# A change to a kernel

A Trainium2 kernel in raw Bass. Each change is traced through the code before it is run; then its result is given, and at the end why.

## The inputs

From the reference program:

~~~python
D_MODEL = 1024
BATCH = 1
SEQ = 256
DEPTH = 2
N_MIXERS = 2
ROPE_THETA = 500000.0
ROT_DIM = 16
Q_BLOCK = 128
NORM_EPS = 1e-6
NEG_INF = -1e30
DA_HEAD_DIM = 64
DA_V_DIM = 2 * DA_HEAD_DIM
DA_HEADS = D_MODEL // DA_V_DIM
NSA_HEAD_DIM = 64
NSA_HEADS = D_MODEL // NSA_HEAD_DIM
NSA_KV_GROUPS = 2
NSA_HEADS_PER_GROUP = NSA_HEADS // NSA_KV_GROUPS
NSA_CMP_BLOCK = 32
NSA_CMP_STRIDE = 16
NSA_CMP_HIDDEN = 4 * NSA_HEAD_DIM
NSA_SEL_BLOCK = 64
NSA_TOP_N = 16
NSA_WINDOW = 512
NSA_FORCE = 1e4
NSA_IN_DIM = NSA_HEADS * NSA_HEAD_DIM + 6 * NSA_KV_GROUPS * NSA_HEAD_DIM + 3 * NSA_HEADS
MOE_GROUPS = 4
MOE_EXPERTS_PER_GROUP = 8
MOE_EXPERTS = MOE_GROUPS * MOE_EXPERTS_PER_GROUP
MOE_TOP_K = 2
MOE_HIDDEN = D_MODEL // 4
GRID_W = 64
ROPE_THETA_2 = 10000.0
EPS = 1e-6
PLE_DIM = 256
MLA_HEADS = 8
MLA_Q_LORA = 256
MLA_KV_LORA = 128
MLA_NOPE = 64
MLA_ROPE = 32
MLA_V = 64
GLA_HEADS = 4
GLA_DK = 64
GLA_DV = 128
GLA_GATE_RANK = 16
GLA_GATE_NORM = 16.0
GLA_CHUNK = 64
def setup_inputs(seed=0):
    out = dict(first_inputs(seed))
    for name, value in second_inputs(seed + 1).items():
        if name != "x":
            out[name + "_2"] = value
    return out
def setup_inputs(seed=0):
    import zlib
    import numpy as np
    out = dict(_drawn_inputs(seed))
    spreads = {}
    factors = {'diff_lambda': 6.576,
     'diff_subln_g': 3.99,
     'nsa_cmp_pos': 8.0,
     'nsa_cmp_b1': 8.0,
     'moe_b_group': 8.0,
     'moe_b_expert': 6.658,
     'mla_q_norm_2': 8.0,
     'mla_kv_norm_2': 8.0,
     'gla_gate_w_fwd_2': 4.258,
     'gla_gate_b_fwd_2': 8.0,
     'gla_gate_w_bwd_2': 4.289,
     'gla_gate_b_bwd_2': 8.0,
     'gla_norm_2': 8.0,
     'gqa_q_norm_2': 8.0,
     'gqa_k_norm_2': 8.0,
     'ple_gate_b_2': 8.0}
    for name, (base, spread) in spreads.items():
        noise = np.random.default_rng([zlib.crc32(name.encode()), seed]).standard_normal(out[name].shape)
        drawn = base * np.exp(spread * noise) if base else spread * noise
        out[name] = __import__('jax').numpy.asarray(drawn.astype(out[name].dtype))
    for name, factor in factors.items():
        out[name] = (out[name] * factor).astype(out[name].dtype)
    return out
~~~

## The kernel

This version passes the check below. Parts that the changes do not touch are left out, as marked.

~~~python
import itertools
import math
from contextlib import ExitStack
import numpy as np
import concourse.bass as bass
from concourse import mybir
F32 = mybir.dt.float32
BF16 = mybir.dt.bfloat16
I32 = mybir.dt.int32
U32 = mybir.dt.uint32
ALU = mybir.AluOpType
ACT = mybir.ActivationFunctionType
AX = mybir.AxisListType.X
P = 128
T = 256
TT = T // P
D = 1024
C = D // P
# ... lines 19 to 29 left out
BLK = 32
E1_BLOCKS = (TOPK * T + E1 * (BLK - 1)) // BLK + 1
E1_GROUPS = E1_BLOCKS // 4
E1_FIXED = (0, 8, 16, 24)
E1_LATER = E1_GROUPS - 1
# ... lines 35 to 40 left out
def _layout():
    at = 0
    for name, n in (("ident", P), ("ones", P), ("mean", P), ("before", P), ("inv_freq", 1),
                    ("ones64", P), ("rot64", P), ("rot_mla", P), ("tri_f", P), ("tri_b", P), ("iota", P), ("slots", 3 * P), ("rot16", P),
                    ("slot_col", E1_GROUPS), ("spill", E1), ("first", E1), ("bump", E1), ("limits", T // BLK), ("pair", E1_GROUPS // 2),
# ... lines 46 to 59 left out
def shape_constants():
    c = np.zeros((P, N_CONST), np.float32)
    def put(name, a):
        at, n = CONST[name]
        c[:a.shape[0], at:at + n] = a
    def rotation(size, base, half, parts):
        r = np.zeros((P, P), np.float32)
        for b in range(base, parts, size):
            for i in range(half):
                r[b + half + i, b + i] = -1.0
                r[b + i, b + half + i] = 1.0
        return r
    i = np.arange(P)
    put("ident", np.eye(P, dtype=np.float32))
    put("ones", np.ones((P, P), np.float32))
    put("mean", np.full((P, P), 1.0 / D, np.float32))
    put("ones64", (i[:, None] // 64 == i[None, :] // 64).astype(np.float32))
    put("rot16", rotation(64, 0, ROT_DIM // 2, P))
    put("rot64", rotation(64, 0, 32, P))
    put("rot_mla", rotation(64, 64, 16, P))
    put("before", (i[:, None] < i[None, :]).astype(np.float32))
    same = i[:, None] // 64 == i[None, :] // 64
    put("tri_f", (same & (i[:, None] <= i[None, :])).astype(np.float32))
    put("tri_b", (same & (i[:, None] >= i[None, :])).astype(np.float32))
# ... lines 84 to 90 stand in the diff
    put("bump", np.broadcast_to(np.where(own < 0, BLK, 0).astype(np.float32), (P, E1)))
    put("first", np.broadcast_to(np.where(own < 0, -BLK, BLK * (E1_AWAY + own)).astype(np.float32), (P, E1)))
    put("spill", np.broadcast_to(np.where(own < 0, 0, -BLK - BLK * (E1_AWAY + own)).astype(np.float32), (P, E1)))
    limits = np.broadcast_to((BLK * np.arange(T // BLK)).astype(np.float32), (E1, T // BLK)).copy()
    limits[list(E1_FIXED), 0] = 2 * T
    put("limits", limits)
    put("pair", np.broadcast_to((2 * BLK * np.arange(E1_GROUPS // 2)).astype(np.float32), (P, E1_GROUPS // 2)))
    t = np.arange(T)
    def axial(rot_dim):
        row, col = (t // 64).astype(np.float32), (t % 64).astype(np.float32)
        axis = rot_dim // 2
        inv = (np.float32(10000.0) ** (-np.arange(0, axis, 2, dtype=np.float32) / np.float32(axis))).astype(np.float32)
        ang = np.concatenate([row[:, None] * inv, col[:, None] * inv], axis=-1)
        return np.cos(ang).astype(np.float32).T, np.sin(ang).astype(np.float32).T
    cos, sin = axial(32)
    cm, sm = np.ones((96, T), np.float32), np.zeros((96, T), np.float32)
    cm[64:96], sm[64:96] = np.tile(cos, (2, 1)), np.tile(sin, (2, 1))
    put("cos_m", cm)
    put("sin_m", sm)
    cos, sin = axial(64)
    put("cos_g", np.tile(cos, (4, 1)))
    put("sin_g", np.tile(sin, (4, 1)))
    put("eighth", (np.arange(48)[None, :] - 16 == i[:, None] // 8).astype(np.float32))
    put("mod8", (np.arange(C)[None, :] == i[:, None] % 8).astype(np.float32))
    put("fold", (i[:, None] % 32 == np.arange(2 * NCMP)[None, :]).astype(np.float32))
    end = np.arange(NCMP) * 16 + 31
    put("cmp_ok", np.concatenate([(end[None, :] <= (i + P * tt)[:, None]) for tt in range(TT)], 1).astype(np.float32))
    put("cmp_bd", ((i[:, None] % 32 // 16 == np.arange(2)[None, :]) & (i[:, None] % 16 < NCMP)).astype(np.float32))
    inv = (np.float32(500000.0) ** (-np.arange(0, ROT_DIM, 2, dtype=np.float32) / np.float32(ROT_DIM))).astype(np.float32)
    put("inv_freq", np.where(i % 64 < ROT_DIM, inv[i % 8], 0.0).astype(np.float32)[:, None])
    return c
def program(nc, A, out):
    ctx = ExitStack()
    with ctx:
        sems = {}
        def S(name):
            if name not in sems:
                sems[name] = ctx.enter_context(nc.semaphore(name))
            return sems[name]
        def sb(name, shape, dt=F32):
            return ctx.enter_context(nc.sbuf_tensor(name, shape, dt))
        ps = ctx.enter_context(nc.psum_tensor("ps", [P, 8, 512], F32))
# ... lines 133 to 156 left out
        st = sb("st", [P, T])
# ... lines 158 to 164 left out
        Lw = sb("Lw", [P, 4, TT])
        affL = sb("affL", [P, 2, TT, E2 + 4])
        Dp = sb("Dp", [P, TT, 2 * P])
        Dg, DAg = Dp[:, :, 0:P], Dp[:, :, P:2 * P]
        Cgb = pn[:, :].rearrange("p (b t) -> p b t", b=2)
        Cg = Cgb[:, 0, :]
        Lp = sb("Lp", [P, 2, TT, E1_GROUPS // 2])
# ... lines 172 to 178 left out
        def K(name, parts=P):
            at, n = CONST[name]
            return cst[0:parts, at:at + n]
# ... lines 182 to 184 left out
        h_tokk = oT[:, :, :].rearrange("p c t -> p (c t)").rearrange("p (a k q) -> p a k q", a=TT, k=C)
        xpair = [vt[:, :].rearrange("p (k s) -> p k s", k=C),
# ... lines 187 to 197 left out
        const4 = CONST["slots"][0], CONST["cos_m"][0]
# ... lines 199 to 224 left out
        R1, at = {}, 0
# ... lines 226 to 296 left out
        n_slot[0] += 12 * E1_GROUPS
# ... lines 298 to 303 left out
        def twice(dst):
            return [(lambda b, g=g: ps[64 * g:64 * g + 64, b, 0:T], dst[64 * half:64 * half + 64, g, :])
                    for g in range(2) for half in range(2)]
# ... lines 307 to 328 left out
        for t in range(2):
            for half in range(2):
                def f(w, bank, t=t, half=half):
                    return [[(ps[32 * (j % 4):32 * (j % 4) + 32, bank, 0:256], blk[:, t, 8 * half + j, :], w[:, j, :],
                              j < 4, j >= 4) for j in range(8)]]
                job(A["nsa_cmp_w1"][0, t, 1024 * half:1024 * half + 1024, :], 8, 256, f,
                    copy_to((lambda b: ps[:, b, 0:256], hpart[:, t, half, :])), need=("blk_ready", 1))
        def f(w, bank):
            gk = [[(ps[64 * half:64 * half + 64, bank, 0:30], w[:, m, 0:64], gh[:, m, :]) for m in range(2)]
                  for half in range(2)]
# ... lines 339 to 357 left out
        n_slot[0] += 12 * E1_GROUPS
# ... lines 359 to 398 left out
        for tt in range(TT):
# ... lines 400 to 410 left out
        def ple_gate_jobs(layer, pairs):
            for s in pairs:
                def ev(bank, s=s):
                    for a in range(2):
                        c0 = T * (2 * s + a)
                        last = nc.scalar.activation(vt[:, c0:c0 + T], ps[:, bank, T * a:T * a + T], ACT.Sigmoid,
                                                    bias=col("ple_gate_b_2", 8 * layer + 2 * s + a))
# ... lines 418 to 434 left out
        def last_bank(pair):
            return (pair + 3) % 4
# ... lines 437 to 495 left out
        def gathered_gain(m, k):
            if m < 2:
                return turned1[:, 0, k:k + 1], turned1[:, 1, k:k + 1]
            return turned2[:, 0, m - 2, k:k + 1], turned2[:, 1, m - 2, k:k + 1]
# ... lines 500 to 563 left out
        def step(kind, pairs, rows, first=True, last=True, out=None, scale=64 ** -0.5, coef=None, cmp=None):
            steps.append(dict(kind=kind, pairs=pairs, rows=rows, first=first, last=last, out=out, scale=scale,
# ... lines 566 to 575 left out
        for c in range(4):
            step("mla", [(qT[0:96, h, :], kT[0:96, h, :], [vm[:, tt, h, :] for tt in range(TT)])
                         for h in (2 * c, 2 * c + 1)], half_rows, out=oT[:, c, :], scale=96 ** -0.5)
# ... lines 579 to 584 left out
        for k, xs in st_span.items():
            for x in xs:
# ... lines 587 to 590 left out
        for k, xs in st_span.items():
            for i, x in enumerate(xs):
# ... lines 593 to 608 left out
        def stat(x, what):
            a = ("max", "bias", "sum", "coef").index(what)
            return mx[:, x["n"] % 2, 4 * a:4 * a + 4]
        at = [flat(qT)[:, 1024 * d:1024 * d + 1024].rearrange("p (a n) -> p a n", a=8) for d in range(2)]
# ... lines 613 to 622 left out
        gdec = [misc[:, 16 + 16 * d:32 + 16 * d].rearrange("p (a n) -> p a n", a=2) for d in range(2)]
        def rtv(first, n, parts=P, **kw):
            v = rt[0:parts, first:first + n]
            return v.rearrange("p (a n) -> p a n", **kw) if kw else v
        rt_lg = rtv(0, 72, a=TT)
        rt_g8, rt_m8, rt_oh4 = rtv(72, 16, a=TT), rtv(88, 16, a=TT), rtv(104, 8, a=TT)
        rt_le, rt_L = rtv(112, 64, a=TT), rtv(304, 64, a=TT)
        rt_oh = rt[:, 176:304].rearrange("p (b a n) -> p b a n", b=2, a=TT)
        rt_c, rt_e, rt_t8 = rtv(432, 20), rtv(452, 8), rtv(460, 8, 32)
        rt_t8b = rtv(1072, 16)
        rt_nblk, rt_nblkB, rt_base, rt_cmp = rtv(468, 1, 32), rtv(470, P, 32), rtv(600, 35), rtv(640, E1_PLACES, 32)
        rt_rank, rt_over, rt_at = rtv(820, 64, a=TT), rtv(884, 32), rtv(980, 64, a=TT)
        rt_selT, rt_m8e = rtv(700, T, E2), rtv(960, 8, E2)
# ... lines 636 to 645 stand in the diff
            for tt in range(TT):
                sp.dma_start(sq[:, 1024 * tt:1024 * tt + 1024], A["x"][0, P * tt:P * tt + P, :]).then_inc(S("x_in"), 16)
            def load(n, dst, src, wait=True):
                if n >= RING:
                    sp.wait_ge(S("slot_used"), n - RING + 1)
                sp.dma_start(dst, src).then_inc(S(f"slot{n % RING}"), 16)
            def load_ada(parts):
                for p in parts:
                    for j in range(4):
                        n, c0 = ada_slot(p, j), 1024 * (p % 6)
                        load(n, ada_view(n),
                             A["ada_w"][p // 6][256 * j:256 * j + 256, c0:c0 + 1024].rearrange("(k p) n -> p k n", p=P))
            n_late = [0]
# ... lines 659 to 685 left out
            def load_experts1(m):
# ... lines 687 to 689 left out
                def fixed(s):
# ... lines 691 to 701 left out
                for s in range(12):
                    fixed(s)
                sp.wait_ge(S("ids_ready"), m + 1)
                for g in range(1, E1_GROUPS):
# ... lines 706 to 777 left out
        def _(pe):
# ... lines 779 to 783 left out
            def project(js):
                for j in js:
# ... lines 786 to 806 left out
                    after(j)
# ... lines 808 to 818 left out
            def after(j):
                while rope_next[0] < r_end and ropes[rope_next[0]][7][0] == "job" and \
                        ropes[rope_next[0]][7][1] < j and rope_next[0] < rope_limit[0]:
                    rope(rope_next[0])
                    rope_next[0] += 1
# ... lines 824 to 941 left out
            def ada_columns(xs, banks):
                pe.wait_ge(S("ada_evac"), 1 + xs[-1] + 1)
                for i, x in enumerate(xs):
# ... lines 945 to 948 left out
            def attention(name):
                xs = st_span[name]
# ... lines 951 to 1013 left out
                scores(xs[0])
                scores(xs[1])
                for i, x in enumerate(xs):
                    if i + 2 < len(xs):
                        scores(xs[i + 2])
# ... lines 1019 to 1027 left out
                    if i >= 1:
                        values(xs[i - 1])
                        if i - 1 in ada:
                            ada_other(ADA_X[name] + ada.index(i - 1))
                values(xs[-1])
# ... lines 1033 to 1074 left out
                    last = tr(ps[:, 5, 128 + 16 * tt:144 + 16 * tt], rt_selT[:, P * tt:P * tt + P], k=E2)
                last.then_inc(S("sel_mm"), 1)
                rank_of(rt_sel(E2), E2, m).then_inc(S("rank_mm"), 1)
                idle_products(4, 1)
            def gather():
                for k in range(C):
                    for tt in range(TT):
                        last = mmul(ps[:, 4 + k // 4, P * (k % 4):P * (k % 4) + P], h_tokk[:, tt, k, :],
                                    Dg[:, tt, :], start=(tt == 0), stop=(tt == 1))
                    if k % 4 == 3:
                        last.then_inc(S("xg_mm"), 1)
            def experts1(m):
                n0, ff, g0, x0 = slot_moe[m], E1_FF, E1_GROUPS * m, E1_HALVES * m
# ... lines 1088 to 1103 stand in the diff
                        w = [slot_of(g, 4 * a + j) for j in range(4)]
                        for k in range(C):
                            if g == 0 and a == 0 and k == 4:
                                pe.wait_ge(S("e1_xg_ready"), x0 + 2)
                            for j in range(4):
                                last = mmul(ps[32 * j:32 * j + 32, a, 0:ff], xs[:, k, s0 + 32 * j:s0 + 32 * j + 32],
                                            w[j][:, ff * k:ff * k + ff], start=(k == 0), stop=(k == C - 1))
                                if k == C - 1:
                                    last.then_inc(S("slot_used"), 1)
                def scatter(g):
                    pe.wait_ge(S("e1_C"), g0 + g + 1)
                    for h in range(2):
                        pe.wait_ge(S(f"e1_Y{h}"), g0 + g + 1)
                        for c in range(4 * h, 4 * h + 4):
# ... lines 1118 to 1124 stand in the diff
                        last = tr(ps[:, 6, P * c:P * c + P], hid[:, c:ff:2])
                    last.then_inc(S("e1_hT_mm"), 1)
                def down(g):
                    pe.wait_ge(S("e1_hidT"), g0 + g + 1)
                    w = [slot_of(g, 8 + j) for j in range(4)]
                    for c in range(2):
                        for h in range(2):
                            for j in range(4):
                                last = mmul(ps[32 * j:32 * j + 32, 6 + h, :], hidT[:, c, 32 * j:32 * j + 32],
                                            w[j][:, D * c + 512 * h:D * c + 512 * h + 512],
                                            start=(c == 0), stop=(c == 1))
# ... lines 1136 to 1144 stand in the diff
                        pe.wait_ge(S("Lw_ready"), m + 1)
                        for a in range(4):
                            for tt in range(TT):
                                o0 = T * (a % 2) + P * tt
# ... lines 1149 to 1163 stand in the diff
                    if i == 0 and s in GUESTS:
                        g = GUESTS.index(s)
                        pe.wait_ge(S(f"guest{g}"), 16 * len(guests[g]) * (l + 1))
                        return [v for x in guests[g] for v in halves(x)]
                    slot_in(e2_slot[l, i, s])
                    return halves(ring[:, e2_slot[l, i, s] % RING, :])
                def gate_up(i):
                    for kk in range(4):
                        if kk % 2 == 0:
                            pe.wait_ge(S("xg_ready"), 2 * (E2_GROUPS * l + i) + kk // 2 + 1)
                        for a in range(2):
                            s = 8 * kk + 4 * a
                            w = [slot_of(i, s + j) for j in range(4)]
# ... lines 1177 to 1267 left out
            def gla_updates():
                await_need(pe, ("job", ev_gv[1]))
                pe.wait_ge(S("at_ready"), 2)
                for d in range(2):
                    for h in range(4):
                        c, half = h // 2, h % 2
                        for n in range(4):
                            tk = slice(64 * (n % 2), 64 * (n % 2) + 64)
                            last = mmul(ps[64 * half:64 * half + 64, gla_u(d, n),
# ... lines 1277 to 1343 left out
            for t in range(2):
                for m in range(2):
                    for half in range(2):
                        last = mmul(ps[:, 6, 32 * (2 * t + m):32 * (2 * t + m) + 30], hpart[:, t, half, P * m:P * m + P],
                                    K("fold"), start=(half == 0), stop=(half == 1))
# ... lines 1349 to 1413 left out
        def _(act):
            func = nc.scalar.activation
            chain = [0]
            def link(ins):
                chain[0] += 1
                ins.then_inc(S("act_chain"), 1)
                act.wait_ge(S("act_chain"), chain[0])
# ... lines 1421 to 1433 left out
            def std(n):
                act.wait_ge(S("sq_mm"), plain(n) + 1)
                func(st[:, :], ps[:, 2, 0:T], ACT.Sqrt, bias=eps_col, scale=1.0 / D).then_inc(S("std_ready"), 1)
            def gain(n):
# ... lines 1438 to 1440 left out
                for c in range(GAIN_ACT):
                    if c % 2 == 0:
                        act.wait_ge(S("xn_ready"), 4 * scaled(n) + c // 2 + 1)
                    by, add = gain_of(n, c)
                    if add is None:
                        last = func(dst[:, c, :], dst[:, c, :], ACT.Copy, scale=by)
                    else:
                        last = func(dst[:, c, :], dst[:, c, :], ACT.Identity, scale=by, bias=add)
# ... lines 1449 to 1462 left out
            def pn_roots(b):
                act.wait_ge(S("pn_mm"), pn_batch[b][-1] + 1)
                for size in sorted({pns[i][2] for i in pn_batch[b]}):
# ... lines 1466 to 1468 left out
                    last = func(pn[:, cols], ps[:, 7, cols], ACT.Sqrt, bias=eps_col, scale=1.0 / size)
# ... lines 1470 to 1474 left out
            def attention(name):
                xs = st_span[name]
                ada = ADA_STEP.get(name, ())
                def exps(x):
# ... lines 1479 to 1482 left out
                    for tt, cols in enumerate([slice(0, P), slice(P, P + T)] if x["causal"] else
                                              [slice(0, T), slice(T, 2 * T)]):
                        for u in range(2):
                            a = 2 * tt + u
                            last = func(p[:, u, cols], ps[:, b + u, cols], ACT.Exp, bias=stat(x, "bias")[:, a:a + 1],
                                        scale=x["scale"], accum_out=stat(x, "sum")[:, a:a + 1])
# ... lines 1489 to 1497 left out
                        last = func(pt[:, :, 0:384], ps[:, 6:8, 0:384], ACT.Copy)
                    else:
                        last = func(pt, ps[:, 6:8, :], ACT.Copy)
                    last.then_inc(S("pt_ready"), 1)
                def after(i):
                    if i in ada:
                        x = ADA_X[name] + ada.index(i)
                        ada_row(x, o_user["ada", x] % 2)
                for i, x in enumerate(xs):
                    exps(x)
                    if name == "nsa" and i == 1:
                        act.wait_ge(S("pct_mm"), 1)
                        func(PcT.rearrange("p g t -> p (g t)"), ps[:, o_user["pc"] % 2, :], ACT.Copy)\
# ... lines 1511 to 1519 stand in the diff
                if tt == 0:
                    act.wait_ge(S("tok_mm"), 2 * m + 2)
                    act.wait_ge(S("rstd_ready"), m + 1)
                rows = h_tokk[:, tt].rearrange("p k q -> p q k"), psf(tok_bank(tt), 2).rearrange("p (q k) -> p q k", k=C)
                if m < 2:
                    last = func(*rows, ACT.Copy, scale=rstd[:, tt:tt + 1])
                else:
                    last = func(*rows, ACT.Identity, scale=rstd[:, tt:tt + 1], bias=away[:, tt:tt + 1])
                if tt == 1:
                    last.then_inc(S("tok_ready"), 1)
            def root(m):
                func(misc[:, 54:55], eps_col, ACT.Sqrt)
                act.wait_ge(S("max_ready"), 2 * m + 1)
                func(rstd, mean_var[:, :, 1], ACT.Sqrt, bias=eps_col).then_inc(S("sum_ready"), 1)
                func(misc[:, 57:58], eps_col, ACT.Exp)
            def route1(m):
                root(m)
                act.wait_ge(S("max_ready"), 2 * m + 2)
                for tt in range(TT):
                    last = func(rt_e[:, 4 * tt:4 * tt + 4], rt_lg[:, tt, 0:4], ACT.Exp, bias=rt_c[:, tt:tt + 1],
# ... lines 1540 to 1544 left out
                tokens(m, 1)
                ada_row(ADA_ROUTER[m], 0)
            def route2(m):
                root(m)
                evacuate(span[f"value{m - 2}"][0:1])
                act.wait_ge(S("max_ready"), 2 * m + 2)
                for tt in range(TT):
                    last = func(affL[:, 0, tt, 0:E2], rt_lg[:, tt, 0:E2], ACT.Exp, bias=rt_c[:, tt:tt + 1],
                                accum_out=rt_c[:, 2 + tt:3 + tt])
                last.then_inc(S("sum_ready"), 1)
                evacuate(span[f"value{m - 2}"][1:3])
                tokens(m, 0)
                tokens(m, 1)
# ... lines 1558 to 1581 stand in the diff
            def experts2(m):
                l = m - 2
                def gathered(n):
                    for h in range(2):
                        act.wait_ge(S("xg_mm"), 2 * n - 1 + h)
                        for c in range(4):
                            by, add = gathered_gain(m, 4 * h + c)
                            last = func(xg[:, 4 * h + c, :], ps[:, 4 + h, P * c:P * c + P], ACT.Identity,
                                        scale=by, bias=add)
                        last.then_inc(S("xg_ready"), 1)
                gathered(E2_GROUPS * l + 1)
                for i in range(E2_GROUPS):
                    n = E2_GROUPS * l + i + 1
# ... lines 1595 to 1603 left out
                    if i + 1 < E2_GROUPS:
                        gathered(n + 1)
# ... lines 1606 to 1608 left out
            def gla_gates():
# ... lines 1610 to 1612 left out
                func(lnb[0], lnb[0], ACT.Exp, scale=-1.0)
                link(func(lnb[1], lnb[1], ACT.Exp, scale=-1.0))
                for d in range(2):
                    func(lnb[d], lnb[d], ACT.Ln, bias=1.0).then_inc(S("ln_ready"), 1)
            def gla_decays():
                for d in range(2):
                    act.wait_ge(S("cum_mm"), d + 1)
                    func(gE[d][0], ps[:, 6 + d, :], ACT.Exp, scale=1.0 / 16.0)
                    func(gE[d][1], ps[:, 6 + d, :], ACT.Exp, scale=-1.0 / 16.0).then_inc(S("e_ready"), 1)
                for d in range(2):
                    act.wait_ge(S("diff_ready"), d + 1)
                    func(gE[d][2], gE[d][2], ACT.Exp, scale=1.0 / 16.0).then_inc(S("el_ready"), 1)
# ... lines 1625 to 1640 left out
            for name in ("gqa_q_norm_2", "gqa_k_norm_2"):
                a, _ = R1[name]
                for half in range(2):
                    param(rowsA[a:a + 1, 1, 64 * half:64 * half + 64], A[name])
# ... lines 1645 to 1679 left out
            for m in range(2):
                func(gh[:, m, :], ps[:, 6, 32 * m:32 * m + 30], ACT.Gelu_apprx_tanh, bias=col("nsa_cmp_b1", m))
            for m in range(2):
                for g in range(2):
                    src = ps[:, 6, 64 + 32 * m + NCMP * g:64 + 32 * m + NCMP * g + NCMP]
                    last = func(gh8[:, m, g, :, 0:NCMP],
                                src.rearrange("p (o n) -> p o n", o=1).to_broadcast([P, 8, NCMP]),
                                ACT.Gelu_apprx_tanh, bias=col("nsa_cmp_b1", 2 + m))
# ... lines 1688 to 1692 left out
            for tt in range(TT):
                last = func(PC[:, tt, :, 0:NCMP], PC[:, tt, :, 0:NCMP], ACT.Exp, scale=0.125)
# ... lines 1695 to 1731 left out
        def _(dve):
            V = nc.vector
            chain = [0]
            def link(ins):
                chain[0] += 1
                ins.then_inc(S("dve_chain"), 1)
                dve.wait_ge(S("dve_chain"), chain[0])
            def pairs(dst, by, op):
                for a in range(4):
                    b = by.rearrange("p (o t) -> p o t", o=1).to_broadcast([P, 2, T])
# ... lines 1742 to 1747 left out
            def scale(n):
# ... lines 1749 to 1751 left out
                link(V.reciprocal(st[:, :], st[:, :]))
                for ins in pairs(hT if n < 4 else xT, st[:, :], ALU.mult):
# ... lines 1754 to 1793 left out
            def router_weights(m, bank=4, c0=128):
# ... lines 1795 to 1798 left out
                by = modA[:, 2 * m + 1, :] if m < 2 else colsA[:, 1, R1["ln1_g_2"][0] + 8 * (m - 2):][:, 0:C]
                link(V.tensor_tensor(wr[m][:, :, :], wr[m][:, :, :],
                                     by.rearrange("p (k o) -> p k o", o=1).to_broadcast([P, C, N_LOGITS[m]]), ALU.mult))
# ... lines 1802 to 1806 left out
            def gain(n):
                dst = hT if n < 4 else xT
                dve.wait_ge(S("xn_ready"), 4 * scaled(n) + 4)
                for c in range(GAIN_ACT, C):
                    by, add = gain_of(n, c)
                    if add is None:
                        last = V.tensor_scalar(dst[:, c, :], dst[:, c, :], by, None, ALU.mult)
                    else:
                        last = V.tensor_scalar(dst[:, c, :], dst[:, c, :], by, add, ALU.mult, ALU.add)
                    last.then_inc(S("h_rest"), 1)
            def norm(n):
                scale(n)
# ... lines 1819 to 1858 left out
            def attention(name):
                xs = st_span[name]
                def neg_max(x):
# ... lines 1862 to 1869 left out
                    V.tensor_scalar(stat(x, "bias"), m, -x["scale"], None, ALU.mult).then_inc(S("nm_ready"), 1)
# ... lines 1871 to 1884 left out
                            r3 = r.rearrange("p (t u) -> p t u", t=TT)
                            link(V.tensor_tensor(r3, r3, x["coef"], ALU.mult))
                        for tt, cols in enumerate((slice(0, P), slice(P, P + T)) if x["causal"] else
                                                  (slice(0, T), slice(T, 2 * T))):
                            w = cols.stop - cols.start
                            rb = r[:, 2 * tt:2 * tt + 2].rearrange("p (u o) -> p u o", o=1).to_broadcast([P, 2, w])
                            last = V.tensor_tensor(p[:, :, cols], p[:, :, cols], rb, ALU.mult)
                    last.then_inc(S("p_ready"), 1)
                def outputs(x):
                    if x["last"]:
                        dve.wait_ge(S("v_done"), x["n"] + 1)
                        V.tensor_copy(x["out"], ps[:, o_user[x["n"]] % 2, 0:T]).then_inc(S("o_evac"), 1)
                neg_max(xs[0])
# ... lines 1898 to 1907 stand in the diff
            def residual(name, m=None, gate=None):
                for j in span[name]:
                    if gate is not None and j == span[name][0]:
                        router_weights(gate)
                    if m is not None and j == span[name][3]:
                        half_moments(m, 0)
                    s, r = jobs[j]["evac"], res_no[j]
                    dve.wait_ge(S(finished(j)[0]), finished(j)[1])
                    if gate is not None:
                        for a in range(2):
                            c = 2 * s + a
                            last = V.scalar_tensor_tensor(xT[:, c, :], ps[:, j % 2, T * a:T * a + T],
                                                          mod[:, gate, 16 + c:17 + c], xT[:, c, :], ALU.mult, ALU.add)
# ... lines 1921 to 1925 left out
            def route1(m):
# ... lines 1927 to 1939 left out
                link(V.tensor_tensor(rt_oh4, iota[:, 0:4].rearrange("p (o n) -> p o n", o=1).to_broadcast([P, TT, 4]),
                                     rt_c[:, 8:10].rearrange("p (a o) -> p a o", o=1).to_broadcast([P, TT, 4]),
                                     ALU.is_equal))
# ... lines 1943 to 1955 left out
                link(V.tensor_tensor(rt_oh.rearrange("p b a n -> p (b a) n"),
                                     iota[:, 0:E1].rearrange("p (o n) -> p o n", o=1).to_broadcast([P, 4, E1]),
                                     rt_c[:, 10:14].rearrange("p (a o) -> p a o", o=1).to_broadcast([P, 4, E1]),
                                     ALU.is_equal))
# ... lines 1960 to 1966 left out
                link(V.tensor_tensor(rt_rank, ps[:, 5, 0:128].rearrange("p (a n) -> p a n", a=TT)[:, :, 0:E1],
                                     K("bump").rearrange("p (o n) -> p o n", o=1).to_broadcast([P, TT, E1]), ALU.add))
                link(V.tensor_tensor(rt_at, rt_rank, K("first").rearrange("p (o n) -> p o n", o=1)
                                     .to_broadcast([P, TT, E1]), ALU.add))
                dve.wait_ge(S("base_mm"), m + 1)
                link(V.tensor_copy(rt_base, ps[:, 4, 64:99]))
                V.tensor_scalar(rt_cmp, iota[0:32, 0:E1_PLACES], rt_base[0:32, 34:35], None, ALU.is_ge)\
                    .then_inc(S("cmp_ready"), 1)
                link(V.scalar_tensor_tensor(rt_over, rt_base[:, 0:E1], float(BLK), K("spill"), ALU.mult, ALU.add))
                over = rt_over.rearrange("p (o n) -> p o n", o=1).to_broadcast([P, TT, E1])
                link(V.scalar_tensor_tensor(rt_rank, rt_rank, float(BLK), over, ALU.is_ge, ALU.mult))
                link(V.tensor_tensor(rt_at, rt_at, rt_rank, ALU.add))
                for a in range(2):
# ... lines 1980 to 1991 stand in the diff
                link(V.tensor_tensor(rt_new[:, 1:E1_PLACES], rt_count[:, 1:E1_PLACES], rt_count[:, 0:E1_PLACES - 1],
                                     ALU.not_equal))
                link(V.memset(rt_new[:, 0:E1_PLACES:E1_LATER], 1.0))
                V.scalar_tensor_tensor(ids[0:1, 1, :], iota[0:1, 0:E1_PLACES], rt_base[0:1, 32:33], rt_new,
                                       ALU.is_lt, ALU.mult).then_inc(S("ids_ready"), 1)
                dve.wait_ge(S("sum_ready"), 2 * m + 2)
                dve.wait_ge(S("e1_ready"), m + 1)
                link(V.tensor_scalar(rt_c[:, 14:16], rt_c[:, 6:8], 1.0, None, ALU.add))
                link(V.tensor_tensor(rt_c[:, 14:16], rt_c[:, 14:16], rt_c[:, 2:4], ALU.mult))
                link(V.reciprocal(Lw[:, 2, :], rt_c[:, 14:16]))
                V.tensor_tensor(Lw[:, 3, :], Lw[:, 2, :], rt_c[:, 6:8], ALU.mult).then_inc(S("Lw_ready"), 1)
                if m == 0:
                    ada_vectors(1, 1, 1, ps[:, 5, 0:T], 3)
# ... lines 2005 to 2007 left out
            def route2(m):
# ... lines 2009 to 2015 left out
                    last = V.tensor_scalar(affL[:, 0, tt, 0:E2], affL[:, 0, tt, 0:E2], rt_c[:, 4 + tt:5 + tt], None, ALU.mult)
                last.then_inc(S("aff_ready"), 1)
                dve.wait_ge(S("affT_mm"), m - 1)
                link(V.tensor_copy(rt_selT, ps[0:E2, 5, 256:512]))
                for r in range(2 * T // E2 // 8):
                    link(V.max(rt_m8e, rt_selT))
                    link(V.match_replace(rt_selT, rt_m8e, rt_selT, -1.0))
                V.tensor_scalar(rt_selT, rt_selT, 0.0, None, ALU.is_lt).then_inc(S("selT_ready"), 1)
                dve.wait_ge(S("sel_mm"), m - 1)
                sel = rt_sel(E2)
                V.tensor_copy(sel, ps[:, 5, 128:160].rearrange("p (a n) -> p a n", a=TT)).then_inc(S("sel_ready"), 1)
                dve.wait_ge(S("sel_ready"), m + 1)
                dve.wait_ge(S("rank_mm"), m + 1)
# ... lines 2029 to 2038 stand in the diff
                at = K("slot_col")[:, g:g + 1]
                link(V.scalar_tensor_tensor(rtmp[:, :], rows_of[:, 0, :], at, rows_of[:, 1, :], ALU.is_equal, ALU.mult))
# ... lines 2041 to 2048 stand in the diff
                    if (m, g) in LATE_ROUTER:
                        router_weights(LATE_ROUTER[m, g], 1, 256)
                    V.tensor_tensor(hid[:, 0:ff], sg[:, 0:ff], ps[:, 1, 0:ff], ALU.mult).then_inc(S("e1_hid"), 1)
                    dve.wait_ge(S("e1_hT_mm"), g0 + g + 1)
                    V.tensor_copy(hidT[:, 0:2, :].rearrange("p c s -> p (c s)"), ps[:, 6, 0:ff])\
                        .then_inc(S("e1_hidT"), 1)
                    if g == 0:
                        dve.wait_ge(S("lr_ready"), m + 1)
                        combine1(0)
# ... lines 2058 to 2068 stand in the diff
                        last.then_inc(S("x_summed"), 1)
                dve.wait_ge(S("x_summed"), 4 * m + 4)
            def dispatch2(l, e):
                def blocks(x):
                    return x.rearrange("p (j s) -> p j s", j=4)
                def column(a, tt):
                    return affL[:, a, tt, e:e + 4].rearrange("p (j o) -> p j o", o=1).to_broadcast([P, 4, 32])
                io = iota[:, 1:33].rearrange("p (o s) -> p o s", o=1).to_broadcast([P, 4, 32])
                for tt in range(TT):
                    last = V.tensor_tensor(blocks(Dg[:, tt, :]), io, column(1, tt), ALU.is_equal)
                last.then_inc(S("D_ready"), 1)
                dve.wait_ge(S("D_ready"), E2_GROUPS * l + e // 4 + 1)
                for tt in range(TT):
                    last = V.tensor_tensor(blocks(DAg[:, tt, :]), blocks(Dg[:, tt, :]), column(0, tt), ALU.mult)
# ... lines 2083 to 2195 left out
            V.tensor_scalar(trib[:, :], K("before"), -NEG, None, ALU.mult)
# ... lines 2197 to 2220 left out
            scale(0)
# ... lines 2222 to 2332 left out
def kernel(**inputs):
# ... lines 2334 to 2337 left out
    for name in _INS + ["consts"]:
        a = np.ascontiguousarray(inputs[name] if name != "consts" else shape_constants())
# ... lines 2340 to 2345 left out
~~~

## The check

Each version is built for the chip and then run in the instruction-level simulator with its race detector on. The run must end, and the outputs must be finite and agree with the reference within bounds. A version can fail by a data race, a semaphore race, a deadlock, NaN or inf, wrong values, a read of memory that it has not written, or a refusal by the build. The simulator fills memory that was never written with NaN and refuses most reads of bytes that still belong to an earlier tile.

## Change 1, to the kernel above

~~~diff
--- before.py
+++ after.py
@@ -84,7 +84,7 @@
     put("iota", np.broadcast_to(i.astype(np.float32), (P, P)))
     lane = BLK * E1_LATER * (i // BLK) + i % BLK
     fixed = BLK * (E1_AWAY + i // BLK) + i % BLK
-    put("slots", np.broadcast_to(np.concatenate([lane - BLK, lane, fixed]).astype(np.float32), (P, 3 * P)))
+    put("slots", np.broadcast_to(np.concatenate([lane, lane + BLK, fixed]).astype(np.float32), (P, 3 * P)))
     g = np.arange(E1_GROUPS)
     put("slot_col", np.where(g[None, :] == 0, fixed[:, None], lane[:, None] + BLK * (g[None, :] - 1)).astype(np.float32))
     own = np.array([E1_FIXED.index(e) if e in E1_FIXED else -1 for e in range(E1)])
@@ -636,10 +636,16 @@
         rt_new, rt_count = rtv(700, E1_PLACES, 1), rtv(750, E1_PLACES, 1)
         def rt_sel(n):
             return rtv(368, TT * n, a=TT)
-        E1_HALVES = E1_GROUPS
+        D0 = st[:, :].rearrange("p (a n) -> p a n", a=TT)
+        E1_PAIRS = E1_GROUPS // 2
+        E1_HALVES = 2 + 2 * E1_PAIRS
+        E1_DISPATCHES = 1 + E1_PAIRS
         LATE_ROUTER = {(0, 2): 2, (0, 4): 3}
+        def pair_slots(p):
+            return 2 * P if p < E1_PAIRS - 1 else P
         def e1_gather_at(g):
-            return g + 2 if g + 2 < E1_HALVES else None
+            p = (g + 1) // 2
+            return (p, (g + 1) % 2) if p < E1_PAIRS else None
         block = ctx.enter_context(nc.Block())
         @block.sync
         def _(sp):
@@ -1088,16 +1094,25 @@
                 def slot_of(g, s):
                     slot_in(n0 + 12 * g + s)
                     return ring[:, (n0 + 12 * g + s) % RING, :]
-                def gather_half(half, bank):
+                def gather_first(half, bank):
                     for k in range(4 * half, 4 * half + 4):
                         for tt in range(TT):
-                            last = mmul(ps[:, bank + k % 4 // 2, T * (k % 2):T * (k % 2) + T], h_tokk[:, tt, k, :],
-                                        Dp[:, tt, :], start=(tt == 0), stop=(tt == 1))
+                            last = mmul(ps[:, bank, P * (k % 4):P * (k % 4) + P], h_tokk[:, tt, k, :],
+                                        D0[:, tt, :], start=(tt == 0), stop=(tt == 1))
+                    last.then_inc(S("e1_xg_mm"), 1)
+                def gather_half(p, half, bank):
+                    if half == 0:
+                        pe.wait_ge(S("e1_D"), E1_DISPATCHES * m + p + 2)
+                    n = pair_slots(p)
+                    for k in range(4 * half, 4 * half + 4):
+                        for tt in range(TT):
+                            last = mmul(ps[:, bank + k % 4 // 2, T * (k % 2):T * (k % 2) + n], h_tokk[:, tt, k, :],
+                                        Dp[:, tt, 0:n], start=(tt == 0), stop=(tt == 1))
                     last.then_inc(S("e1_xg_mm"), 1)
                 def gate_up(g):
-                    xs = xpair[g // 2 % 2]
-                    s0 = P * (1 - g if g < 2 else g % 2)
-                    pe.wait_ge(S("e1_xg_ready"), x0 + (1 if g == 0 else min(g + 2, E1_HALVES)))
+                    xs = xpair[(g - 1) // 2 % 2 if g else 1]
+                    s0 = P * ((g - 1) % 2) if g else 0
+                    pe.wait_ge(S("e1_xg_ready"), x0 + (2 * ((g - 1) // 2) + 4 if g else 1))
                     for a in range(2):
                         if a == 1 and (m, g) in LATE_ROUTER:
                             router_rows(LATE_ROUTER[m, g], 1, 256)
@@ -1118,7 +1133,8 @@
                             last = mmul(ps[:, 2 + c // 2, T * (c % 2):T * (c % 2) + T], Yg[:, P * c:P * c + P],
                                         Cgb[:, g % 2, :], start=(g == 0 and c % 2 == 0),
                                         stop=(g == E1_GROUPS - 1 and c % 2 == 1), skip_group_check=True)
-                    return last
+                            if g == E1_GROUPS - 1 and c % 2:
+                                last.then_inc(S("e1_y_mm"), 1)
                 def hidden_T(g):
                     pe.wait_ge(S("e1_hid"), g0 + g + 1)
                     for c in range(2):
@@ -1136,9 +1152,9 @@
                                 if c == 1 and h == 1:
                                     last.then_inc(S("slot_used"), 1)
                 pe.wait_ge(S("tok_ready"), m + 1)
-                pe.wait_ge(S("e1_D"), E1_GROUPS // 2 * m + 1)
-                gather_half(0, 0)
-                gather_half(1, 6)
+                pe.wait_ge(S("e1_D"), E1_DISPATCHES * m + 1)
+                gather_first(0, 0)
+                gather_first(1, 6)
                 for g in range(E1_GROUPS):
                     gate_up(g)
                     if g == 0:
@@ -1149,15 +1165,14 @@
                                 last = mmul(ps[:, 2 + a // 2, o0:o0 + P], Lw[:, a, tt:tt + 1].to_broadcast([P, P]), ident,
                                             start=True, stop=True)
                         last.then_inc(S("lr_mm"), 1)
+                        gather_half(0, 0, 4)
                     if g:
                         scatter(g - 1)
                     hidden_T(g)
                     if (at := e1_gather_at(g)) is not None:
-                        if at % 2 == 0:
-                            pe.wait_ge(S("e1_D"), E1_GROUPS // 2 * m + at // 2 + 1)
-                        gather_half(at % 2, 0)
+                        gather_half(*at, 0)
                     down(g)
-                scatter(E1_GROUPS - 1).then_inc(S("e1_y_mm"), 1)
+                scatter(E1_GROUPS - 1)
             def experts2(m):
                 l = m - 2
                 def slot_of(i, s):
@@ -1511,9 +1526,10 @@
                             .then_inc(S("pct_ready"), 1)
                     if i >= 1:
                         move(xs[i - 1])
-                    if i >= 2:
-                        after(i - 2)
+                    if i >= 3:
+                        after(i - 3)
                 move(xs[-1])
+                after(len(xs) - 3)
                 after(len(xs) - 2)
                 after(len(xs) - 1)
             def tokens(m, tt):
@@ -1558,24 +1574,33 @@
                 evacuate(span[f"value{m - 2}"][3:])
             def experts1(m):
                 n0, ff, x0 = slot_moe[m], E1_FF, E1_HALVES * m
-                def gathered(at, bank):
-                    act.wait_ge(S("e1_xg_mm"), x0 + at + 1)
+                def gathered_first(half, bank):
+                    act.wait_ge(S("e1_xg_mm"), x0 + half + 1)
                     for c in range(4):
-                        k = 4 * (at % 2) + c
-                        by, add = gathered_gain(m, k)
-                        last = func(xpair[at // 2 % 2][:, k, :], ps[:, bank + c // 2, T * (c % 2):T * (c % 2) + T],
+                        by, add = gathered_gain(m, 4 * half + c)
+                        last = func(xpair[1][:, 4 * half + c, 0:P], ps[:, bank, P * c:P * c + P],
                                     ACT.Identity, scale=by, bias=add)
                     last.then_inc(S("e1_xg_ready"), 1)
-                gathered(0, 0)
-                gathered(1, 6)
+                def gathered(p, half, bank):
+                    act.wait_ge(S("e1_xg_mm"), x0 + 2 * p + half + 3)
+                    n = pair_slots(p)
+                    for c in range(4):
+                        k = 4 * half + c
+                        by, add = gathered_gain(m, k)
+                        last = func(xpair[p % 2][:, k, 0:n], ps[:, bank + c // 2, T * (c % 2):T * (c % 2) + n],
+                                    ACT.Identity, scale=by, bias=add)
+                    last.then_inc(S("e1_xg_ready"), 1)
+                gathered_first(0, 0)
+                gathered_first(1, 6)
                 for g in range(E1_GROUPS):
                     act.wait_ge(S("slot_used"), n0 + 12 * g + 4)
                     func(sg[:, 0:ff], ps[:, 0, 0:ff], ACT.Silu).then_inc(S("e1_sg"), 1)
                     if g == 0:
                         act.wait_ge(S("lr_mm"), m + 1)
                         func(sqb[:, :], psf(2, 2), ACT.Copy).then_inc(S("lr_ready"), 1)
+                        gathered(0, 0, 4)
                     if (at := e1_gather_at(g)) is not None:
-                        gathered(at, 0)
+                        gathered(*at, 0)
                     act.wait_ge(S("slot_used"), n0 + 12 * g + 12)
                     for h in range(2):
                         func(Yg[:, 512 * h:512 * h + 512], ps[:, 6 + h, :], ACT.Copy).then_inc(S(f"e1_Y{h}"), 1)
@@ -1898,10 +1923,10 @@
                 neg_max(xs[1])
                 for i, x in enumerate(xs):
                     normalise(x)
+                    if i >= 2:
+                        outputs(xs[i - 2])
                     if i + 2 < len(xs):
                         neg_max(xs[i + 2])
-                    if i >= 2:
-                        outputs(xs[i - 2])
                 for x in xs[-2:]:
                     outputs(x)
                 dve.wait_ge(S("o_evac"), o_after[name])
@@ -1980,12 +2005,12 @@
                     last = V.tensor_tensor(rt_oh[:, a, :, :], rt_oh[:, a, :, :], rt_at, ALU.mult)
                 link(last)
                 link(V.tensor_reduce(Lw[:, 0:2, :], rt_oh, AX, ALU.add))
+                dispatch_first()
                 link(V.tensor_tensor(Lp[:, :, :, :].rearrange("p b a n -> p (b a) n"),
                                      Lw[:, 0:2, :].rearrange("p b (a o) -> p (b a) o", o=1)
                                      .to_broadcast([P, 2 * TT, E1_GROUPS // 2]),
                                      K("pair").rearrange("p (o n) -> p o n", o=1)
                                      .to_broadcast([P, 2 * TT, E1_GROUPS // 2]), ALU.subtract))
-                dispatch1(0)
                 dve.wait_ge(S("count_mm"), m + 1)
                 V.tensor_scalar(ids[0:1, 0, :], ps[0:1, 4, 256:256 + E1_PLACES], -1.0, None, ALU.add)
                 link(V.tensor_copy(rt_count, ps[0:1, 4, 256:256 + E1_PLACES]))
@@ -2029,10 +2054,18 @@
                 rk = ps[:, 5, 0:128].rearrange("p (a n) -> p a n", a=TT)[:, :, 0:E2]
                 link(V.scalar_tensor_tensor(affL[:, 1, :, 0:E2], rk, 1.0, sel, ALU.add, ALU.mult))
             def dispatch1(pair):
-                slots = K("slots")[:, 0:2 * P] if pair else K("slots")[:, P:3 * P]
+                n = pair_slots(pair)
+                slots = K("slots")[:, 0:n]
                 for tt in range(TT):
-                    link(V.tensor_scalar(Dp[:, tt, :], slots, Lp[:, 0, tt, pair:pair + 1], None, ALU.is_equal))
-                    last = V.scalar_tensor_tensor(Dp[:, tt, :], slots, Lp[:, 1, tt, pair:pair + 1], Dp[:, tt, :],
+                    link(V.tensor_scalar(Dp[:, tt, 0:n], slots, Lp[:, 0, tt, pair:pair + 1], None, ALU.is_equal))
+                    last = V.scalar_tensor_tensor(Dp[:, tt, 0:n], slots, Lp[:, 1, tt, pair:pair + 1], Dp[:, tt, 0:n],
+                                                  ALU.is_equal, ALU.add)
+                last.then_inc(S("e1_D"), 1)
+            def dispatch_first():
+                fixed = K("slots")[:, 2 * P:3 * P]
+                for tt in range(TT):
+                    link(V.tensor_scalar(D0[:, tt, :], fixed, Lw[:, 0, tt:tt + 1], None, ALU.is_equal))
+                    last = V.scalar_tensor_tensor(D0[:, tt, :], fixed, Lw[:, 1, tt:tt + 1], D0[:, tt, :],
                                                   ALU.is_equal, ALU.add)
                 last.then_inc(S("e1_D"), 1)
             def combine1(g):
@@ -2041,8 +2074,7 @@
                 V.tensor_tensor(Cgb[:, g % 2, :], rtmp[:, 0:T], rtmp[:, T:2 * T], ALU.add).then_inc(S("e1_C"), 1)
             def experts1(m):
                 n0, ff, g0, x0 = slot_moe[m], E1_FF, E1_GROUPS * m, E1_HALVES * m
-                dve.wait_ge(S("e1_xg_mm"), x0 + 2)
-                dispatch1(1)
+                dispatch1(0)
                 for g in range(E1_GROUPS):
                     dve.wait_ge(S("e1_sg"), g0 + g + 1)
                     dve.wait_ge(S("slot_used"), n0 + 12 * g + 8)
@@ -2058,11 +2090,12 @@
                         dve.wait_ge(S("e1_C"), g0 + 1)
                     if g + 1 < E1_GROUPS:
                         combine1(g + 1)
-                    if g % 2 and g // 2 + 2 < E1_GROUPS // 2:
-                        dve.wait_ge(S("e1_xg_mm"), x0 + g + 3)
-                        dispatch1(g // 2 + 2)
-                dve.wait_ge(S("e1_y_mm"), m + 1)
+                    if g % 2 == 0 and g // 2 + 1 < E1_PAIRS:
+                        dve.wait_ge(S("e1_xg_mm"), x0 + g + 4)
+                        dispatch1(g // 2 + 1)
                 for c in range(C):
+                    if c % 2 == 0:
+                        dve.wait_ge(S("e1_y_mm"), 4 * m + c // 2 + 1)
                     last = V.scalar_tensor_tensor(xT[:, c, :], ps[:, 2 + c // 2, T * (c % 2):T * (c % 2) + T],
                                                   mod[:, m, 40 + c:41 + c], xT[:, c, :], ALU.mult, ALU.add)
                     if c % 2:
~~~

### Trace

**Step 1. The diff, hunk by hunk.**
- Constants: `slots` becomes [lane, lane+BLK, fixed].
- Names: `D0` is a view of `st`. `E1_PAIRS`, `E1_DISPATCHES`, `pair_slots` are new, `E1_HALVES` gets a new value, and `e1_gather_at` now returns (pair, half).
- PE: `gather_first` reads `D0`. `gather_half` gets a pair, an `e1_D` wait and width n. `gate_up` gets new `xs`, `s0` and `e1_xg_ready` values.
- PE: `scatter` increments `e1_y_mm` per bank in the last group.
- PE main loop: `gather_first` into banks 0 and 6, `gather_half(0, 0, 4)` into banks 4-5 at g=0, later halves into banks 0-1.
- ACT: attention's `after` runs one trip later. `gathered_first` and `gathered` are rewritten.
- DVE: `outputs` moves before `neg_max`. `dispatch_first` is added and `dispatch1` rewritten. The experts1 waits and the `e1_y_mm` waits change.

**Step 2. Numbers.** `rt_oh` spans 128 = 2·2·32 columns, so E1 is 32. E1_BLOCKS = (512 + 992)//32 + 1 = 48, E1_GROUPS = 12, E1_LATER = 11. Hence E1_PAIRS = 6, E1_HALVES = 14, E1_DISPATCHES = 7. `pair_slots` gives 256 for p = 0..4 and 128 for p = 5.

**Step 3. Slots.** Does pair p fetch the right groups? `Lp` is Lw − 64p. Columns 0:128 match lane + 64p, which `slot_col` gives for g = 2p+1. Columns 128:256 match lane + 32 + 64p, which is g = 2p+2. For p=0 these are groups 1 and 2; for p=2, groups 5 and 6; for p=5, group 11 alone. The places matched stay in 0..43, the set covered before. `dispatch_first` compares unshifted `Lw` with `fixed`, which is `slot_col` for g=0. The values are consistent.

**Step 4. `D0` on `st`.** `st` is [P, 256] F32, and the view is [P, 2, 128]. DVE writes all of it before `e1_D` reaches 7m+1, and PE waits for `E1_DISPATCHES * m + 1`. `link(V.tensor_reduce(Lw...))` precedes the reads of `Lw`. The next printed ACT writer, `std(n)`, waits on `sq_mm`, a PE product placed in a later norm. Other users of `st` may be in left-out lines; nothing printed conflicts.

**Step 5. Dispatch counts.** Per m: `dispatch_first` gives 1, and `dispatch1(0..5)` bring it to 7. DVE loops with g = 0, 2, 4, 6, 8 issue pairs 1..5, and g=10 gives 6 < 6, false. Before overwriting `Dp` it waits `x0 + g + 4`. At g=0 that is 4, both halves of pair 0; at g=8 it is 12, both halves of pair 4. PE waits 7m+p+2, which for p=5 is 7m+7. Does any cycle arise? PE's gather of pair 1 at g=1 needs DVE's end of trip 0, which needs pair 0's halves, issued by PE in trip 0. No cycle.

**Step 6. Banks 4-5 at g=0.** DVE in `route1` reads bank 4, and for m=0 `ada_vectors` takes bank 5. `gather_half(0, 0, 4)` waits for `dispatch1(0)`, which is later on DVE, so those DVE reads precede it. ACT's `gathered(0, 0, 4)` reads banks 4-5. The overwriter is `scatter(0)`, which waits `e1_Y{h}`; ACT raises that after the read, and the Trainium skill's PSUM page calls the ScalarE queue strict FIFO. The lr product uses banks 2-3 only. Closed by `pe.wait_ge(S(f"e1_Y{h}"), g0 + g + 1)`.

**Step 7. xpair.** Group 0 reads `xpair[1]`, columns 0:128; groups 1-2 read `xpair[0]`; groups 3-4 `xpair[1]`. ACT writes pair 1 into `xpair[1]` after waiting for its gather product, issued after `gate_up(0)` and `gate_up(1)`. Pair 2 overwrites `xpair[0]` after a product issued behind `gate_up(3)`. Both overwrites wait for the old readers.

**Step 8. Banks 0-1 between a gather and the next gate_up.** At trip g, PE writes the half given by `e1_gather_at(g)` into banks 0-1: g=0 gives (0,1), g=1 gives (1,0), g=2 gives (1,1), g=9 gives (5,0), g=10 gives (5,1). The write itself is safe: `hidden_T(g)` waits `e1_hid`, which follows ACT's read of bank 0 through `e1_sg` and DVE's read of bank 1. ACT then reads banks 0-1 in `gathered(*at, 0)`. Next, `gate_up(g+1)` writes `ps[32 * j:..., a, 0:ff]` with a = 0, 1. What makes it wait for ACT's read?

Its wait is `x0 + (2 * ((g - 1) // 2) + 4 if g else 1)`. Ready increments are numbered 1-2 for `gathered_first`, 3-4 for pair 0, 5-6 for pair 1.
- `gate_up(1)`: value 4. The half gathered in trip 0 is number 4. Covered.
- `gate_up(2)`: (2−1)//2 = 0, value 4. The half gathered in trip 1 is pair 1 half 0, number 5. Not covered.
- `gate_up(3)`: value 6, half (1,1) is number 6. Covered.
- `gate_up(4)`: value 6, but trip 3 gathered (2,0), number 7. Not covered.
- `gate_up(10)`: value 12, but trip 9 gathered (5,0), number 13. Not covered.
- `gate_up(11)`: value 14, covered.

The old value `min(g + 2, E1_HALVES)` for g=2 was 4 halves, whose last was the one gathered in trip 1, so it did order this.

**Step 9. Another order for trip 1 to 2?** PE's waits after `gather_half(1, 0, 0)`: `down(1)` waits `e1_hidT` ≥ g0+2 and the weight slots. DVE raises `e1_hidT` after `e1_hT_mm`, and `e1_sg` for group 1 came from an ACT instruction before `gathered(1, 0, 0)`. So neither implies that read. `gate_up(2)` adds the slots, whose printed loads are issued by SP on `slot_used` (PE) and `ids_ready` (DVE). The body of `slot_in` is left out, though ACT is nowhere printed as a source for it. The k==4 wait is for g=0 only. `router_rows` comes at a == 1, after bank 0 was written. `scatter(1)`, with its `e1_Y` waits, comes after `gate_up(2)`. ACT's read of banks 0-1 and PE's write to the same columns are therefore unordered. PSUM does not arbitrate such overlaps; the PSUM page of the Trainium skill names a TensorE write against a ScalarE read on one bank and quadrant as a collision.

**Step 10. Remaining places.** `e1_y_mm` rises four times per m, at c = 1, 3, 5, 7, and DVE waits 4m + c//2 + 1 before bank 2 + c//2: consistent. In attention, `after(i - 3)` in the loop plus the three calls at the end cover each index once. ACT's `after(j)` needs scores j+3 and the transposes of j+2. The lines that would fully show PE's bank wait are left out, and the printed order shows no cycle. `outputs(i - 2)` waits on `v_done`, which PE reaches without `neg_max(i + 2)`.

**Step 11. Weighing.** Values, counts and the bank 4-5 detour trace clean. The missing order in Step 8 exists in every run, at even groups 2 to 10, whatever the timing, since the detector works on ordering between accesses. The forecast is a reported race on PSUM bank 0 between ACT's evacuation of pair 1 half 0 and PE's gate product of group 2.

Verdict before the run: it fails with a data race (chance of passing: 7 in 100).

### Result

The version failed with a data race.

~~~text
PsumBankConflict: PSUM bank conflict (core 0): PE WRITE(ps) and the earlier Activation READ(ps) both use PSUM bank 0, partitions 0-31, and nothing orders them: the earlier instruction is Activation instruction #136 and engine PE is only synchronized with Activation instructions through #134.
Prior Instruction I-13178 : ACT Activation out=[dt.float32@yT_set+256:[[2048, 128], [1, 256]]] in=[dt.float32@ps_set+256:[[4096, 128], [1, 256]], dt.float32@rows1_set+1033:[[1100, 128], [1, 1]], dt.float32@rows1_set+1025:[[1100, 128], [1, 1]], 0] func=ActivationFunctionType.Identity 
Current Instruction I-5624 :  PE Matmult wait:S[slot3]>=112 out=[dt.float32@ps_set:[[4096, 32], [1, 256]]] in=[dt.float32@ring_set:[[24576, 128], [1, 256]], dt.float32@vt_set+128:[[2048, 128], [1, 32]]] start_tensor_calc=True stop_tensor_calc=False tile_size=(128, 32) tile_position=(0, 0) 
~~~

## Trying a fix

Step 8 found it. Activation #136 reads `ps_set+256` in bank 0 and writes `yT_set+256`, `xpair[1]`: half (1,0), trip 1. PE's write reads `vt_set+128`, group 2, and is synchronized only through #134. `gate_up(g)` must await ready increment g+3, which also covers groups 4 to 10.

~~~diff
--- before.py
+++ after.py
@@ -1113,5 +1113,5 @@
                     xs = xpair[(g - 1) // 2 % 2 if g else 1]
                     s0 = P * ((g - 1) % 2) if g else 0
-                    pe.wait_ge(S("e1_xg_ready"), x0 + (2 * ((g - 1) // 2) + 4 if g else 1))
+                    pe.wait_ge(S("e1_xg_ready"), x0 + (g + 3 if g else 1))
                     for a in range(2):
                         if a == 1 and (m, g) in LATE_ROUTER:
~~~

The wait now counts every half read through trip g-1: 5 for group 2, 13 for group 10, 14 for group 11, which equals `E1_HALVES`. It never falls below the value the operands need. ACT's awaited read depends on a product that PE issued in trip g-1, so no cycle arises. The remaining risk is a hidden fault in the attention reordering or among left-out users of `st`, `vt` and `yT`; it is smaller than the evidence for a pass. Chance of passing: 86 in 100.

The patched version passed the check.

The run confirms that g+3 orders `gate_up` behind ACT's read at every even group from 2 to 10, and that no second fault shows in the simulator; the patched version was not run on a chip. The patch cures the fault by waiting for the half last gathered into banks 0 and 1, and keeps the whole regrouping. It gives up only the overlap of ACT's evacuation with the next `gate_up`, which was the race.

## Why change 1 failed

The deciding rule is in the message and the Trainium skill's PSUM page: two engines may not use one bank and quadrant unordered, even at disjoint columns. By that page, an actual overlap on a chip raises `PSUM_COLLISION` and can give wrong data (not run). Before the change, `min(g + 2, E1_HALVES)` protected these lines: it counted the half gathered in trip g-1 as well as the operands.

The trace in hindsight. The forecast was right. Step 8 decided it, and Step 9 ruled out the other waits. The c = 0 read shares columns 0:256 with PE's write; the reported c = 1 read shares only the bank. Step 9 relied on the unseen body of `slot_in`, and the result settles that it gives no ordering with ACT's read. Step 10's attention reordering and Step 4's other users of `st` rested on left-out lines; the patched version keeps both and shows no fault there in the simulator.

To carry over. When a change renumbers or regroups the events that a semaphore counts, recompute each wait for every buffer it guards: here one wait covered both the operand becoming ready and the PSUM bank being emptied, and only the first was kept for even groups.
